# A change to a kernel

A Trainium2 kernel in raw Bass. Each change is traced through the code before it is run; then its result is given, and at the end why.

## The inputs

From the reference program:

~~~python
D_MODEL = 1024
BATCH = 1
SEQ = 512
DEPTH = 1
DEC_BATCH = 1
DEC_SEQ = 64
PAST_LEN = 256
CHUNK = 64
D_CONV = D_MODEL
CONV_A_WIDTH = 3
N_HEADS = 8
HEAD_K = 128
HEAD_V = 128
KEY_DIM = N_HEADS * HEAD_K
VAL_DIM = N_HEADS * HEAD_V
QKV_DIM = 2 * KEY_DIM + VAL_DIM
CONV_B_WIDTH = 4
D_FF = 4 * D_MODEL
N_ADA = 6
EPS = 1e-6
IN_SPLITS = (D_CONV, D_CONV, D_CONV, KEY_DIM, KEY_DIM, VAL_DIM, VAL_DIM, N_HEADS, N_HEADS, D_MODEL, D_MODEL)
D_IN = sum(IN_SPLITS)
kernel_name = 'hybrid_shortconv_gdn_stream_step'
_drawn_inputs = setup_inputs
def setup_inputs(seed: int = 0) -> dict:
    key = jax.random.key(seed)
    ks = jax.random.split(key, 32)
    nrm = lambda k, shape, s: jax.random.normal(k, shape, jnp.float32) * s
    L = DEPTH
    dt = jnp.exp(jax.random.uniform(ks[20], (L, N_HEADS), jnp.float32, np.log(1e-3), np.log(1e-1)))
    return {
        'x_prompt': nrm(ks[0], (BATCH, SEQ, D_MODEL), 1.0),
        'x_sample': nrm(ks[1], (DEC_BATCH, DEC_SEQ, D_MODEL), 1.0),
        'cache_conv_a': nrm(ks[2], (L, DEC_BATCH, CONV_A_WIDTH - 1, D_CONV), 1.0),
        'cache_conv_qkv': nrm(ks[3], (L, DEC_BATCH, CONV_B_WIDTH - 1, QKV_DIM), 1.0),
        'state_delta': nrm(ks[4], (L, DEC_BATCH, N_HEADS, HEAD_K, HEAD_V), 0.1),
        'c_prompt': nrm(ks[5], (BATCH, D_MODEL), 1.0),
        'c_sample': nrm(ks[6], (DEC_BATCH, D_MODEL), 1.0),
        'ada_w': nrm(ks[7], (L, D_MODEL, N_ADA * D_MODEL), D_MODEL ** -0.5),
        'ada_b': nrm(ks[8], (L, N_ADA * D_MODEL), 0.02),
        'norm1_g': 1.0 + nrm(ks[9], (L, D_MODEL), 0.02),
        'norm2_g': 1.0 + nrm(ks[10], (L, D_MODEL), 0.02),
        'w_in': nrm(ks[11], (L, D_MODEL, D_IN), D_MODEL ** -0.5),
        'conv_a_w': nrm(ks[12], (L, CONV_A_WIDTH, D_CONV), CONV_A_WIDTH ** -0.5),
        'conv_qkv_w': nrm(ks[13], (L, CONV_B_WIDTH, QKV_DIM), CONV_B_WIDTH ** -0.5),
        'a_log': jnp.log(jax.random.uniform(ks[14], (L, N_HEADS), jnp.float32, 1.0, 16.0)),
        'dt_bias': dt + jnp.log(-jnp.expm1(-dt)),
        'out_norm_g': 1.0 + nrm(ks[15], (L, HEAD_V), 0.02),
        'w_a_out': nrm(ks[16], (L, D_CONV, D_MODEL), D_CONV ** -0.5),
        'w_b_out': nrm(ks[17], (L, VAL_DIM, D_MODEL), VAL_DIM ** -0.5),
        'w_o': nrm(ks[18], (L, D_MODEL, D_MODEL), D_MODEL ** -0.5),
        'w_ff1': nrm(ks[19], (L, D_MODEL, D_FF), D_MODEL ** -0.5),
        'w_ff2': nrm(ks[21], (L, D_FF, D_MODEL), D_FF ** -0.5),
        'final_ada_w': nrm(ks[22], (D_MODEL, 2 * D_MODEL), D_MODEL ** -0.5),
        'final_ada_b': nrm(ks[23], (2 * D_MODEL,), 0.02),
        'final_norm_g': 1.0 + nrm(ks[24], (D_MODEL,), 0.02),
    }
def setup_inputs(seed=0):
    import zlib
    import numpy as np
    out = dict(_drawn_inputs(seed))
    spreads = {}
    factors = {'norm2_g': 4.569,
     'out_norm_g': 22.59,
     'final_norm_g': 28.458,
     'final_ada_b': 3.03,
     'cache_conv_a': 5.16}
    for name, (base, spread) in spreads.items():
        noise = np.random.default_rng([zlib.crc32(name.encode()), seed]).standard_normal(out[name].shape)
        drawn = base * np.exp(spread * noise) if base else spread * noise
        out[name] = __import__('jax').numpy.asarray(drawn.astype(out[name].dtype))
    for name, factor in factors.items():
        out[name] = (out[name] * factor).astype(out[name].dtype)
    return out
~~~

## The kernel

This version passes the check below. Parts that the changes do not touch are left out, as marked.

~~~python
import concourse.bass as bass
from concourse import mybir
from concourse.bass import ds
F32 = mybir.dt.float32
F32R = mybir.dt.float32r
ALU = mybir.AluOpType
ACT = mybir.ActivationFunctionType
P = 128
D = 1024
KT = D // P
TP, TS = 512, 64
T = TP + TS
HALF = T // 2
CH = 64
NCH = T // CH
H = 8
HP = H // 2
# ... lines 18 to 24 left out
N_QKV, N_MIX, N_TAIL, N_WA, N_WB, N_WO, N_FF = 0, 24, 56, 72, 80, 88, 96
N_ALL = 160
# ... lines 27 to 36 left out
class Chain:
    def __init__(self, eng, sem):
        self.eng, self.sem, self.n, self.base = eng, sem, 0, 0
    def link(self, ins):
        ins.then_inc(self.sem, 1)
        self.n += 1
        self.wait()
    def wait(self):
        self.eng.wait_ge(self.sem, self.base + self.n)
    def note(self, ins):
        ins.then_inc(self.sem, 1)
# ... lines 48 to 56 left out
def build(nc, t_in, t_out):
# ... lines 58 to 74 left out
    xT = sb("xT", [P, KT, T], at=r_x)
    a_hi = sb("a_hi", [P, KT, T], F32R)
    a_lo = sb("a_lo", [P, KT, T], F32R)
# ... lines 78 to 82 left out
    Q, K, V = qkv[:, 0:8, :], qkv[:, 8:16, :], qkv[:, 16:24, :]
    U = sb("U", [P, KT, T], at=r_u)
    b_hi = sb("b_hi", [P, KT, T], F32R, at=r_u)
    b_lo = sb("b_lo", [P, KT, T], F32R, at=r_v)
# ... lines 87 to 93 left out
    ones = sb("ones", [P, P])
# ... lines 95 to 102 left out
    c_act = sb("c_act", [P, KT, 2])
    mrow_l = sb("mrow_l", [P, 512], at=r_rows)
    tokv = sb("tokv", [P, NCH, 16])
    tails = sb("tails", [P, 2, (WB - 1) * NQKV + (WA - 1) * KT])
    bias = sb("bias", [P, 8])
# ... lines 108 to 110 left out
    acc = sb("acc", [P, 2, 584], at=r_acc)
# ... lines 112 to 133 left out
    mm = sb("mm", [P, 2, HP, CH], at=r_ds + 19456)
    kbe = sb("kbe", [P, HP, P], at=r_ds + 21504)
    kdt = sb("kdt", [P, HP, P], at=r_ds + 23552)
    vb = sb("vb", [P, HP, P], at=r_ds + 25600)
    st = sb("st", [P, H, P], at=r_ds + 27648)
    AS = 3
    ada_w = sb("ada_w", [P, AS, 2 * D], at=r_ds)
    rs = sb("rs", [P, 2, T], at=r_ds + 24576)
    og = [sb("og_0", [P, T], at=r_rows), sb("og_1", [P, T], at=r_ds + 29184)]
    rstd2 = sb("rstd2", [P, T], at=r_ds + 24576)
# ... lines 144 to 146 left out
    dp = nc.alloc_psum_tensor("dp", [P, 4, 512], F32)
    B0, B1, B2, B3 = (dp[:, i, :] for i in range(4))
    x_spill = nc.dram_tensor("x_spill", [P, KT, T], F32, kind="Internal").ap()
    names = """rows_in x_in ab_in s_in s_out pool_ready consts zeros_ready
        dve_own act_own pool_own
        vecs_t vecs_done xt_ready xt_done sq_done ss_all rstd_done t_done hi_split h_ready c_act ada0_used row_v row_a
        ada_rows ada_row_sb ada_t mod_done ada_used
        ab_split ab_hi_done ab_ready ab_rows tok_t tok_done spilled x_back_in
        w_hi_done w_lo_done tile_done bank_free
        pads_done tails_done acc_free conv_done qkv_done
        pc_sb ph_sb pb_sb prod_done u_done prod_free pads_a
# ... lines 158 to 164 stand in the diff
    raw_full = [nc.alloc_semaphore(f"w_raw_full{i}") for i in range(RAW)]
    ada_full = [nc.alloc_semaphore(f"ada_full{i}") for i in range(8)]
    late_full = [nc.alloc_semaphore(f"late_full{i}") for i in range(3)]
    A = t_in
    w_in, w_a, w_b, w_o = A["w_in"][0], A["w_a_out"][0], A["w_b_out"][0], A["w_o"][0]
    w_ff1, w_ff2 = A["w_ff1"][0], A["w_ff2"][0]
    def wt(w, col, row=0):
        return w.rearrange("(k p) n -> p k n", p=P)[:, ds(row, KT) if not isinstance(row, int) else slice(row, row + KT),
                                                    ds(col, P)]
    ada_v = A["ada_w"][0].rearrange("(k p) n -> p k n", p=P)
# ... lines 175 to 180 left out
    def _(sp):
# ... lines 182 to 199 left out
        for k in range(KT):
            sp.dma_start(ada0_w[:, k, :], ada_v[:, k, 0:2 * D]).then_inc(ada_full[k], 16)
        sp.wait_ge(S["zeros_ready"], 1)
        v = w_in.rearrange("(k p) n -> p k n", p=P)
        with nc.allow_non_contiguous_dma(reason="16 columns"):
            sp.dma_start(ab_raw[:, :, 0:8], v[:, :, C_AB:C_AB + 8]).then_inc(S["ab_in"], 16)
            sp.dma_start(ab_raw[:, :, 32:40], v[:, :, C_AB + 8:C_AB + 16]).then_inc(S["ab_in"], 16)
            sp.dma_start(bias[0:H, 0:1], A["dt_bias"].rearrange("l h -> h l")).then_inc(S["ab_in"], 16)
            sp.dma_start(bias[0:H, 1:2], A["a_log"].rearrange("l h -> h l")).then_inc(S["ab_in"], 16)
# ... lines 209 to 217 left out
        sp.dma_start(x_spill, xT[:, :, :]).then_inc(S["spilled"], 16)
# ... lines 219 to 227 left out
        def group8(n0, w, col=0, row=0):
            with sp.Fori(0, 2) as i:
                for j in range(4):
                    load(n0 + 4 * i + j, i + n0 // 4, j, wt(w, col + j * P + i * (4 * P), row))
# ... lines 232 to 234 left out
        sp.wait_ge(S["og_split"], 1 + KT)
# ... lines 236 to 249 left out
    def _(pool):
        ch = Chain(pool, S["pool_own"])
        ch.note(pool.memset(ones[:, :], 1.0))
# ... lines 253 to 257 left out
        ch.note(pool.memset(bias[:, :], 0.0))
        ch.link(pool.memset(ab_raw[:, :, :], 0.0))
        ch.link(pool.affine_select(out=ident[:, :], in_=ident[:, :], compare_op=ALU.not_equal, fill=1.0, base=0,
                                   pattern=[[-1, P]], channel_multiplier=1))
        pool.memset(bias[:, 2:3], EPS).then_inc(S["consts"], 1)
        pool.memset(bias[:, 3:4], -0.5 * 4.852030263919617).then_inc(S["consts"], 1)
        pool.memset(acc[:, 1, 576:584], 0.0).then_inc(S["zeros_ready"], 1)
        pool.memset(acc[:, 0, 0:1], 0.0).then_inc(S["acc_free"], 2)
        pool.memset(acc[:, 0, 1:2], 0.0).then_inc(S["tails_done"], 2)
        pool.memset(acc[:, 0, 2:3], 0.0).then_inc(S["o_free"], 1)
# ... lines 268 to 273 stand in the diff
            b, base = slice(64 * p, 64 * p + 64), 0
            ch.link(pool.affine_select(out=id64[b, :], in_=id64[b, :], compare_op=ALU.not_equal, fill=1.0,
                                       base=base, pattern=[[-1, CH]], channel_multiplier=1))
            ch.link(pool.affine_select(out=neg[b, :], in_=neg[b, :], compare_op=ALU.is_ge, fill=-1e30,
                                       base=base, pattern=[[1, CH]], channel_multiplier=-1))
        for l in range(LEVELS):
            s = 1 << l
            v = lvl[:, l, :].rearrange("p (g r) -> p g r", r=2 * s)
            ch.link(pool.memset(v[:, :, s:2 * s], -1.0))
            for p in range(2):
                b = slice(64 * p, 64 * p + 64)
                w = v[b, :, s:2 * s]
                ch.link(pool.affine_select(out=w, in_=w, compare_op=ALU.is_ge, fill=0.0, base=0,
                                           pattern=[[-2 * s, CH // (2 * s)], [0, s]], channel_multiplier=1))
                ch.link(pool.affine_select(out=w, in_=w, compare_op=ALU.is_ge, fill=0.0, base=s - 1,
                                           pattern=[[2 * s, CH // (2 * s)], [0, s]], channel_multiplier=-1))
        pool.memset(acc[:, 0, 6:7], 0.0).then_inc(S["pool_ready"], 1)
# ... lines 291 to 294 left out
        pool.wait_ge(S["h_ready"], KT)
        with pool.Fori(0, NQKV // 2) as i:
# ... lines 297 to 306 left out
        def pads(i):
# ... lines 308 to 311 left out
            pool.tensor_copy(acc[:, 0, 514:516], cache_a[:, i, :]).then_inc(S["pads_a"], 1)
        def tails_of(i):
            pool.wait_ge(S["prod_done"], i + 1)
            pool.tensor_copy(tails_a[:, 0, i, :], acc[:, 0, 512:514])
            pool.tensor_copy(tails_a[:, 1, i, :], acc[:, 0, 578:580]).then_inc(S["tails_done"], 1)
        def chunk_first(c):
            pool.wait_ge(S["s_done"], c + 1)
            cols = ds(c * CH, CH)
            pool.tensor_tensor(sq[:, 0], K[:, :, cols], K[:, :, cols], ALU.mult).then_inc(S["sq_ready"], 1)
            pool.tensor_tensor(sq[:, 1], Q[:, :, cols], Q[:, :, cols], ALU.mult).then_inc(S["sq_ready"], 1)
            pool.tensor_tensor(vc[:, :, :], V[:, :, cols], ones[:, 0:CH].unsqueeze(1).to_broadcast([P, H, CH]), ALU.mult)\
                .then_inc(S["vc_done"], 1)
        def chunk_blocks(c):
            pool.wait_ge(S["at_done"], c + 1)
            for l in range(LEVELS):
                if l == 3:
                    pool.wait_ge(S["mt_done"], c + 1)
                elif l > 3:
                    pool.wait_ge(S["p1_ready"], c * NEXP + (l - 3))
                m = lvl[:, l, :].unsqueeze(1).to_broadcast([P, HP, CH])
                pool.tensor_tensor(nb[:, l % 3], at_[:, :, :], m, ALU.mult).then_inc(S["nb_done"], 1)
        pool.wait_ge(S["conv_done"], NQKV)
        pool.wait_ge(S["acc_free"], NQKV + 2)
        with pool.Fori(0, KT) as i:
# ... lines 336 to 344 left out
        pool.wait_ge(S["s_done"], NCH + 1)
        pool.dma_start(t_out["s_s"][0, 0].rearrange("h k v -> k h v"), st[:, :, :]).then_inc(S["s_out"], 16)
        def ada_load(m):
            if m >= AS:
                pool.wait_ge(S["ada_used"], m - AS + 1)
# ... lines 350 to 364 stand in the diff
        for g, (cb, ca) in enumerate((("cq_p", "ca_p"), ("cq_s", "ca_s"))):
            pool.dma_start(t_out[cb][0, 0].rearrange("j (n p) -> (j n) p", p=P), tail_rows[g][0:nb_, :])\
                .then_inc(S["caches_out"], 16)
            pool.dma_start(t_out[ca][0, 0].rearrange("j (n p) -> (j n) p", p=P), tail_rows[g][nb_:nb_ + na_, :])\
                .then_inc(S["caches_out"], 16)
    @block.tensor
    def _(pe):
        T_ = nc.tensor
        def products(n, b, hi, lo, ready=None, start=0, k0=0, k1=KT):
            if k0 == 0:
                pe.wait_ge(S["w_lo_done"], n + 1)
                pe.wait_ge(S["bank_free"], n + 1)
            for k in range(k0, k1):
                if ready:
                    pe.wait_ge(S[ready], start + k + 1)
                for wp, ap in ((w_hi, hi), (w_hi, lo), (w_lo, hi)):
                    for h in range(2):
                        last = T_.matmul(gp[:, 2 * b + h, 0:HALF], wp[:, b, k, :],
                                         ap[:, k, h * HALF:(h + 1) * HALF],
                                         start=(k == 0 and wp is w_hi and ap is hi),
                                         stop=(k == KT - 1 and wp is w_lo))
            if k1 == KT:
                last.then_inc(S["tile_done"], 1)
        def ada(r, bank, weights, wait):
            for k in range(KT):
                wait(k)
# ... lines 391 to 397 stand in the diff
            n = min(P, NVEC - g * P)
            last = T_.transpose(B0[:, g * P:g * P + n], vrows[0:n, g, :], ident[0:n, 0:n])
        last.then_inc(S["vecs_t"], 1)
        pe.wait_ge(S["x_in"], 32)
        pe.wait_ge(S["vecs_done"], 1)
        def sums(f, name, a, b, n=0):
            pe.wait_ge(S[name], n + f + 1)
            for h, bank in enumerate((a, b)):
                last = T_.matmul(bank[:, 0:HALF], ones[:, :], acc[:, f % 2, h * HALF:(h + 1) * HALF],
                                 start=(f == 0), stop=(f == KT - 1))
            last.then_inc(S["ss_all"], 1)
        for f in range(KT):
# ... lines 410 to 412 left out
            for t in range(4):
                T_.transpose(gp[:, 2 * b, t * P:(t + 1) * P], x_tok[:, t, f * P:(f + 1) * P], ident[:, :])
            T_.transpose(gp[:, 2 * b + 1, 0:TS], x_tok[0:TS, 4, f * P:(f + 1) * P], ident[0:TS, 0:TS])\
                .then_inc(S["xt_ready"], 1)
            if f:
                sums(f - 1, "sq_done", B0, B3)
        sums(KT - 1, "sq_done", B0, B3)
        pe.wait_ge(S["c_act"], 1)
        pe.wait_ge(S["ada_row_sb"], 1)
        ada(0, B1, lambda k: ada0_w[:, k, :], lambda k: pe.wait_ge(ada_full[k], 16))
        def ada_columns(bank, src, n):
            pe.wait_ge(S["ada_row_sb"], n)
            for s in range(4):
                last = T_.transpose(bank[:, s * P:(s + 1) * P], src[:, s * P:(s + 1) * P], ident[:, :])
            last.then_inc(S["ada_t"], 1)
        ada_columns(B2, mrow, 2)
        pe.wait_ge(S["ab_split"], 1)
        pe.wait_ge(S["mod_done"], 1)
        for k in range(KT):
            pe.wait_ge(S["h_ready"], k + 1)
            for wp, ap in ((ab_hi, a_hi), (ab_hi, a_lo), (ab_lo, a_hi)):
                for h, bank in enumerate((B1, B2)):
                    last = T_.matmul(bank[0:CH, 0:HALF], wp[:, k, :], ap[:, k, h * HALF:(h + 1) * HALF],
                                     start=(k == 0 and wp is ab_hi and ap is a_hi),
                                     stop=(k == KT - 1 and wp is ab_lo))
        last.then_inc(S["ab_ready"], 1)
        with pe.Fori(0, NQKV // 4) as i:
            for j in range(4):
                products(4 * i + j, j % 2, a_hi, a_lo)
# ... lines 442 to 444 left out
        for c in range(NCH):
            for p in range(2):
                sel = ident[:, :].rearrange("p (q r) -> p q r", q=4)[:, :, p:H:2]
                last = T_.matmul(B2[64 * p:64 * p + 64, 16 * c:16 * c + 16], rows[:, c * CH:(c + 1) * CH], sel,
# ... lines 449 to 455 stand in the diff
                for h in range(H):
                    last = T_.matmul(bank[:, h * CH:(h + 1) * CH], ident[:, q + h:q + h + 1].to_broadcast([P, P]),
                                     rows[:, ds(c * CH, CH)], start=True, stop=True)
            last.then_inc(S["bc_ready"], 1)
        def squares(c):
            pe.wait_ge(S["o_free"], c + 1)
            for g, bank in enumerate((B0, B1)):
                pe.wait_ge(S["sq_ready"], 2 * c + g + 1)
                last = T_.matmul(bank[:, :], ones[:, :], sq[:, g], start=True, stop=True)
            last.then_inc(S["ss_ready"], 1)
        def turn(c):
            pe.wait_ge(S["kq_done"], c + 1)
            pe.wait_ge(S["vc_done"], c + 1)
            for hp in range(HP):
                T_.transpose(B0[:, hp * P:(hp + 1) * P], kq[:, 0, 2 * hp:2 * hp + 2, :].rearrange("p h i -> p (h i)"), ident[:, :])
            for hp in range(HP):
                last = T_.transpose(B1[:, hp * P:(hp + 1) * P], vc[:, 2 * hp:2 * hp + 2, :].rearrange("p h i -> p (h i)"), ident[:, :])
            last.then_inc(S["tr_ready"], 1)
            pe.wait_ge(S["dd_done"], c + 1)
            for p, hp, h, b in heads:
                last = T_.matmul(B2[b, hp * P:(hp + 1) * P], kq[:, 0, h, :], kq[:, :, h, :], start=True, stop=True)
# ... lines 477 to 507 left out
        def w_product(c):
            pe.wait_ge(S["m_done"], (c + 1) * NEXP)
            pe.wait_ge(S["tokmul_done"], c + 1)
            for p, hp, h, b in heads:
                bank = (B0, B1)[p]
# ... lines 513 to 524 left out
        def o_product(c):
            pe.wait_ge(S["vn_done"], c + 1)
            pe.wait_ge(S["qd_done"], c + 1)
            for p, hp, h, b in heads:
                bank = (B0, B1)[p]
# ... lines 530 to 532 left out
            for p, hp, h, b in heads:
                bank = (B2, B3)[p]
# ... lines 535 to 572 left out
            v_product(c)
            part(29, 30)
            o_product(c)
            part(30, 32)
# ... lines 577 to 585 stand in the diff
                    products(n0 + 4 * i + j, j % 2, hi, lo, ready, start)
                    if between and j % 2 == 0:
# ... lines 588 to 624 stand in the diff
        for g in range(2):
            T_.transpose(dp[0:nt, 2 + g, 0:P], tails[:, g, :], ident[:, :]).then_inc(S["tail_t"], 1)
        pe.wait_ge(S["yo_done"], KT)
        for t in range(5):
# ... lines 629 to 631 left out
            for f in range(KT):
                last = T_.transpose(gp[0:rows_n, 2 * (t % 2) + f // 4, (f % 4) * P:(f % 4 + 1) * P],
# ... lines 634 to 636 left out
    def _(act):
        AC = nc.scalar.activation
        ch = Chain(act, S["act_own"])
# ... lines 640 to 642 left out
        def bank(b):
            return gp[:, 2 * b:2 * b + 2, 0:HALF]
# ... lines 645 to 647 left out
        for g, name in enumerate(("c_p", "c_s")):
            a0 = VEC[name][0]
            last = AC(c_act[:, :, g], vecs[:, a0:a0 + KT], ACT.Silu)
        last.then_inc(S["c_act"], 1)
        for f in range(KT):
# ... lines 653 to 655 left out
            AC(xT[:, f, TP:T], gp[:, 2 * b + 1, 0:TS], ACT.Copy).then_inc(S["xt_done"], 1)
            act.wait_ge(S["xt_done"], f + 1)
            if f >= 2:
                act.wait_ge(S["ss_all"], f - 1)
            else:
                act.wait_ge(S["pool_ready"], 1)
            AC(acc[:, b, 0:T], xT[:, f, :], ACT.Square).then_inc(S["sq_done"], 1)
        def rstd(out, banks, name, n, scale):
            act.wait_ge(S[name], n)
            for h, bk in enumerate(banks):
                ch.note(AC(out[:, h * HALF:(h + 1) * HALF], bk[:, 0:HALF], ACT.Ln, bias=bias[:, 2:3], scale=scale))
            ch.wait()
            return AC(out[:, :], out[:, :], ACT.Exp, scale=-0.5)
        rstd(rstd1[:, :], (B0, B3), "ss_all", KT, 1.0 / D).then_inc(S["rstd_done"], 1)
        def ada_rows(bk, dst, n, r):
            act.wait_ge(S["ada0_used"] if r == 0 else S["ada_used"], n)
            AC(dst[:, :], bk[:, :], ACT.Copy).then_inc(S["ada_row_sb"], 1)
# ... lines 673 to 675 left out
        for f in range(KT):
            act.wait_ge(S["t_done"], f + 1)
            AC(a_hi[:, f, :], xp[:, f % 2, 0:T], ACT.Copy).then_inc(S["hi_split"], 1)
# ... lines 679 to 689 left out
        AC(bias[0:H, 5:6], bias[0:H, 4:5], ACT.Copy, scale=-1.0).then_inc(S["row_a"], 1)
# ... lines 691 to 696 left out
        with act.Fori(0, NQKV // 4) as i:
            for j in range(4):
# ... lines 699 to 703 left out
                AC(xp[:, b, 6 + TP:6 + T], gp[:, 2 * b + 1, TP - HALF:HALF], ACT.Copy).then_inc(S["bank_free"], 1)
# ... lines 705 to 707 left out
                AC(qkv[:, n, TP:T], acc[:, b, TP + 3:T + 3], ACT.Silu).then_inc(S["acc_free"], 1)
        def free(n, group, j):
            w_split(n + 2, group + (j + 2) // 4, (j + 2) % 4)
        def evac(n, b, out, func=ACT.Copy, scale=1.0, also=None, value=0):
# ... lines 712 to 714 left out
            AC(halves(out), bank(b), func, scale=scale).then_inc(S["bank_free"], 1)
        def chunk_norms(c):
            act.wait_ge(S["bc_ready"], c + 1)
            AC(eg[:, :, :], B2.rearrange("p (h i) -> p h i", h=H), ACT.Exp).then_inc(S["eg_done"], 1)
# ... lines 719 to 723 left out
            AC(sq[:, 1], sq[:, 1], ACT.Exp, scale=-0.5, bias=bias[:, 3:4]).then_inc(S["rkq_done"], 1)
            act.wait_ge(S["dd_done"], c + 1)
            AC(dec[:, :, :], dec[:, :, :], ACT.Exp).then_inc(S["dec_done"], 1)
        def step_copy(c, l):
            act.wait_ge(S["p1_ready"], c * NEXP + l)
            AC(p1[:, :, :], B3[:, 0:HP * CH].rearrange("p (h i) -> p h i", h=HP), ACT.Copy).then_inc(S["p1_done"], 1)
        def chunk_out(c):
# ... lines 731 to 735 left out
            AC(vn[:, :, :], B3.rearrange("p (h v) -> p h v", h=HP), ACT.Copy).then_inc(S["vn_done"], 1)
# ... lines 737 to 740 left out
            last.then_inc(S["o_free"], 1)
        act.wait_ge(S["spilled"], 16)
        act.wait_ge(S["tails_done"], NQKV + 2)
        with act.Fori(0, KT) as i:
# ... lines 745 to 759 left out
            evac(n0 + 3, 1, xT[:, i, :])
# ... lines 761 to 763 left out
        act.wait_ge(S["kq_done"], NCH)
        act.wait_ge(S["vc_done"], NCH)
        for j in range(4):
            n, t = N_TAIL + j, j // 2
# ... lines 768 to 774 left out
            if j == 2:
                chunk_out(KT)
        for t in range(2):
            act.wait_ge(S["bank_free"], N_TAIL + 4 + 2)
# ... lines 779 to 785 stand in the diff
                    evac(n, 0, V[:, t, :], ACT.Silu)
                    free(n, 14 + i, j)
                    AC(xT[:, t, :], xT[:, t, :], ACT.Tanh, scale=0.5).then_inc(S["ga_done"], 1)
# ... lines 789 to 794 stand in the diff
            AC(a_hi[:, t, :], U[:, t, :], ACT.Copy).then_inc(S["u_hi"], 1)
        def o_norm(i):
            act.wait_ge(S["oss_ready"], i + 1)
            for e in range(2):
                for h in range(2):
                    ch.note(AC(rs[:, e, h * HALF:(h + 1) * HALF], dp[:, 2 * e + h, 0:HALF], ACT.Ln,
                               bias=bias[:, 2:3], scale=1.0 / P))
            ch.wait()
            AC(rs[:, :, :], rs[:, :, :], ACT.Exp, scale=-0.5).then_inc(S["rs_done"], 1)
        def og_hi(t, e):
            act.wait_ge(S["og_done"], t + 1)
            AC(b_hi[:, t, :], og[e][:, :], ACT.Copy).then_inc(S["og_hi"], 1)
        act.wait_ge(S["u_split"], KT)
        with act.Fori(0, 2) as i:
            ch.loop(i, 8)
            for j in range(4):
                n, b = N_WA + 4 * i + j, j % 2
                evac(n, b, xp[:, b, 0:T], scale=0.5, also="tmp_free", value=4 * i + j + 1)
                free(n, 18 + i, j)
                if j % 2 == 0:
                    o_norm(2 * i + j // 2)
                else:
# ... lines 817 to 823 stand in the diff
                evac(n, b, xp[:, b, 0:T], scale=0.5, also="tmp_free", value=8 + 4 * i + j + 1)
                free(n, 20 + i, j)
                act.wait_ge(S["y_done"], 4 * i + j + 1)
                AC(a_hi[:, 4 * i + j, :], acc[:, b, 0:T], ACT.Copy).then_inc(S["y_hi"], 1)
        ada_rows(B2, mrow_l, 2 * KT, 2)
# ... lines 829 to 847 stand in the diff
                    n, b, t = n0 + 4 * i + j, j % 2, 4 * i + j
                    evac(n, b, xp[:, b, 0:T], also="tmp_free", value=n - N_WA + 1)
                    free(n, n0 // 4 + i, j)
                    act.wait_ge(S["tmp_free"], n - N_WA + 3)
                    AC(f_hi[q % 2][:, t, :], acc[:, b, 0:T], ACT.Copy).then_inc(S["f_hi_done"], 1)
        def ff2(q, n0):
            with act.Fori(0, 2) as i:
                for j in range(4):
                    n, b = n0 + 4 * i + j, j % 2
# ... lines 857 to 862 stand in the diff
        for t in range(KT):
            n, b = N_ALL - KT + t, t % 2
# ... lines 865 to 872 stand in the diff
            AC(tail_rows[g][0:nt, :], dp[0:nt, 2 + g, 0:P], ACT.Copy).then_inc(S["tail_sb"], 1)
        for t in range(5):
            rn = P if t < 4 else TS
            act.wait_ge(S["yt_ready"], t + 1)
# ... lines 877 to 879 left out
    def _(dve):
        V_ = nc.vector
        TT, TS_, STT = V_.tensor_tensor, V_.tensor_scalar, V_.scalar_tensor_tensor
        ch = Chain(dve, S["dve_own"])
        GR = ((0, slice(0, TP)), (1, slice(TP, T)))
        def lo_split(n, j):
            dve.wait_ge(S["w_hi_done"], n + 1)
            TT(w_lo[:, j % 2, :, :], w_raw[:, j, :, :], w_hi[:, j % 2, :, :].bitcast(F32), ALU.subtract)\
                .then_inc(S["w_lo_done"], 1)
        dve.wait_ge(S["vecs_t"], 1)
        V_.tensor_copy(vecs[:, :], B0[:, 0:NVEC]).then_inc(S["vecs_done"], 1)
        dve.wait_ge(S["vecs_done"], 1)
        V_.memset(B1, 0.0).then_inc(S["ada_row_sb"], 1)
        def columns(r, bk, bias_name, b0):
            dve.wait_ge(S["ada_t"], r + 1)
            a0 = VEC[bias_name][0] + b0
            src = bk.rearrange("p (s j q) -> p j s q", s=4, j=4)[:, :, :, 0:2]
            bs = vecs[:, a0:a0 + 16].rearrange("p (j s) -> p j s", j=4).unsqueeze(3).to_broadcast([P, 4, 4, 2])
            return TT(mod[:, r].rearrange("p (j s) g -> p j s g", j=4), src, bs, ALU.add)
        def scale_of(k, r, b0, gname):
            a0 = VEC[gname][0]
            g = vecs[:, a0:a0 + KT].unsqueeze(2).to_broadcast([P, KT, 2])
            ch.link(TS_(scales[:, k], mod[:, r, b0:b0 + KT, :], 1.0, None, ALU.add))
            return TT(scales[:, k], scales[:, k], g, ALU.mult)
        ch.link(columns(0, B2, "ada_b", 0))
        scale_of(0, 0, KT, "norm1_g").then_inc(S["mod_done"], 1)
        dve.wait_ge(S["mod_done"], 1)
        dve.wait_ge(S["rstd_done"], 1)
        dve.wait_ge(S["ab_hi_done"], 1)
        TT(ab_lo[:, :, :], ab_raw[:, :, :], ab_hi[:, :, :].bitcast(F32), ALU.subtract).then_inc(S["ab_split"], 1)
        def modulate(f, rstd, k, r, b0):
            t = xp[:, f % 2, 0:T]
            if f >= 2:
                dve.wait_ge(S["h_ready"], k * KT + f - 1)
# ... lines 914 to 918 left out
        def low(f, n):
            dve.wait_ge(S["hi_split"], n + f + 1)
            TT(a_lo[:, f, :], xp[:, f % 2, 0:T], a_hi[:, f, :].bitcast(F32), ALU.subtract).then_inc(S["h_ready"], 1)
# ... lines 922 to 928 left out
        for j in range(2):
            lo_split(j, j)
        dve.wait_ge(S["h_ready"], KT)
        ch.link(V_.memset(xp[:, :, 0:3], 0.0))
        dve.wait_ge(S["row_a"], 1)
        ch.note(V_.memset(cmask[0:H, :], 1.0))
        ch.link(STT(ab_sp[0:CH, :], ab_sb[0:CH, :], 0.0, ab_e[0:CH, :], ALU.max, ALU.add))
        ch.note(V_.memset(cmask[0:H, :].rearrange("p (c i) -> p c i", i=CH)[:, :, 0:1], 0.0))
        TS_(row_g[0:H, :], ab_sp[0:H, :], bias[0:H, 5:6], None, ALU.mult).then_inc(S["row_v"], 1)
        dve.wait_ge(S["row_v"], 1)
        ch.wait()
        ch.link(V_.tensor_tensor_scan(rows[0:H, :], cmask[0:H, :], row_g[0:H, :], 0.0, ALU.mult, ALU.add))
        rv = rows[0:H, :].rearrange("p (c i) -> p c i", i=CH)
        TT(row_g[0:H, :].rearrange("p (c i) -> p c i", i=CH), rv[:, :, CH - 1:CH].to_broadcast([H, NCH, CH]), rv,
           ALU.subtract).then_inc(S["row_v"], 1)
        dve.wait_ge(S["row_a"], 2)
        TT(rows[96:96 + H, :], row_e[0:H, :], row_b[0:H, :], ALU.mult).then_inc(S["ab_rows"], 1)
        c0 = VEC["conv_qkv_w"][0]
        cw = vecs[:, c0:c0 + WB * NQKV].rearrange("p (j n) -> p j n", j=WB)
        W = TP + 3 + TS
        with dve.Fori(0, NQKV // 4) as i:
            ch.loop(i, 12)
# ... lines 951 to 956 stand in the diff
                for tap in range(1, WB):
                    ins = STT(acc[:, b, 0:W], xp[:, b, tap:tap + W], cw[:, tap, ds(n, 1)], acc[:, b, 0:W],
                              ALU.mult, ALU.add)
                    if tap < WB - 1:
# ... lines 961 to 967 stand in the diff
        dve.wait_ge(S["ab_rows"], 1)
        dve.wait_ge(S["row_a"], 3)
        V_.memset(st[:, :, :], 0.0).then_inc(S["s_done"], 1)
        dve.wait_ge(S["tok_done"], 1)
        V_.memset(bias[:, 7:8], 0.0).then_inc(S["u_done"], 1)
        par = [(p, slice(64 * p, 64 * p + 64)) for p in range(2)]
        def tok(c, q, n):
            return tokv[:, c, 4 * q:4 * q + 4].unsqueeze(2).to_broadcast([P, HP, n])
        def chunk_decay(c):
            dve.wait_ge(S["eg_done"], c + 1)
            v2 = B2.rearrange("p (h e i) -> p e h i", h=HP, e=2)
            v3 = B3.rearrange("p (h e i) -> p e h i", h=HP, e=2)
            for p, b in par:
                ch.note(TT(dec[b], v2[b, p], tok(c, 0, CH)[b], ALU.subtract))
            ch.wait()
            TT(dec[:, :, :], dec[:, :, :], neg[:, :].unsqueeze(1).to_broadcast([P, HP, CH]), ALU.add)\
                .then_inc(S["dd_done"], 1)
            dve.wait_ge(S["rkq_done"], c + 1)
            cols = ds(c * CH, CH)
            TT(kq[:, 0], K[:, :, cols], sq[:, 0], ALU.mult)
            TT(kq[:, 1], Q[:, :, cols], sq[:, 1], ALU.mult).then_inc(S["kq_done"], 1)
# ... lines 989 to 994 left out
        def chunk_tokens(c):
            dve.wait_ge(S["tr_ready"], c + 1)
            TT(qd[:, :, :], kq[:, 1], eg[:, :, :], ALU.mult).then_inc(S["qd_done"], 1)
# ... lines 998 to 1000 left out
            TT(qkt[:, :, :], v[:, :, 1, :], dec[:, :, :], ALU.mult).then_inc(S["at_done"], 1)
# ... lines 1002 to 1004 left out
            TT(vb[:, :, :], v_v, tok(c, 1, P), ALU.mult).then_inc(S["tokmul_done"], 1)
            dve.wait_ge(S["nb_done"], c * LEVELS + 1)
            TT(mm[:, 1], nb[:, 0], id64[:, :].unsqueeze(1).to_broadcast([P, HP, CH]), ALU.add).then_inc(S["mt_done"], 1)
            dve.wait_ge(S["m0_ready"], c + 1)
            V_.tensor_copy(mm[:, 0], B3[:, 0:HP * CH].rearrange("p (h i) -> p h i", h=HP)).then_inc(S["m0_done"], 1)
# ... lines 1010 to 1017 left out
        def state(c):
            dve.wait_ge(S["ds_ready"], c + 1)
            for h in range(H):
                hp, bk = h // 2, (B2, B3)[h % 2]
# ... lines 1022 to 1027 left out
        with dve.Fori(0, KT) as i:
# ... lines 1029 to 1038 left out
            TT(acc[:, 0, 4 + TP:4 + T], xp[:, 0, TP:T], xp[:, 1, TP:T], ALU.mult).then_inc(S["prod_done"], 1)
# ... lines 1040 to 1043 left out
            ch.link(STT(acc[:, 1, 0:WM], acc[:, 0, 1:1 + WM], caw[:, 1, ds(i, 1)], acc[:, 1, 0:WM], ALU.mult, ALU.add))
            step_add(i, 3)
            STT(acc[:, 1, 0:WM], acc[:, 0, 2:2 + WM], caw[:, 2, ds(i, 1)], acc[:, 1, 0:WM], ALU.mult, ALU.add)\
# ... lines 1047 to 1050 left out
            TT(U[:, i, 0:TP], acc[:, 1, 0:TP], xp[:, 0, 0:TP], ALU.mult)
            TT(U[:, i, TP:T], acc[:, 1, TP + 2:T + 2], xp[:, 0, TP:T], ALU.mult).then_inc(S["u_done"], 1)
            lo_split(n0 + 4, 0)
            step_add(i, 5)
            state(i)
            lo_split(n0 + 5, 1)
            ch.end(KT)
        chunk_decay(KT)
        lo_split(N_TAIL + 2, 2)
        chunk_tokens(KT)
        step_add(KT, 1)
        lo_split(N_TAIL + 3, 3)
        for l in (2, 3, 4):
            step_add(KT, l)
        lo_split(N_TAIL + 4, 0)
        step_add(KT, 5)
# ... lines 1067 to 1075 stand in the diff
        og_g = vec("out_g")
        with dve.Fori(0, 2) as i:
            ch.loop(i, 4)
            for j in range(4):
                t, b = 4 * i + j, j % 2
                n = N_WA + t
                dve.wait_ge(S["bank_free"], n + 1 + 2)
# ... lines 1083 to 1089 stand in the diff
                    for e in range(2):
                        STT(og[e][:, :], og[e][:, :], og_g, V[:, t + e, :], ALU.mult, ALU.mult)\
                            .then_inc(S["og_done"], 1)
                else:
                    for e in range(2):
                        dve.wait_ge(S["og_hi"], t + e)
# ... lines 1096 to 1107 stand in the diff
                n = N_WB + t
                dve.wait_ge(S["bank_free"], n + 1 + 2)
                ins = STT(acc[:, b, 0:T], K[:, t, :], 1.0, xp[:, b, 0:T], ALU.add, ALU.mult)
                ins.then_inc(S["tmp_free"], 1)
                dve.wait_ge(S["tmp_free"], 2 + KT + t + 1)
                TT(acc[:, b, 0:T], acc[:, b, 0:T], xT[:, t, :], ALU.add).then_inc(S["y_done"], 1)
# ... lines 1114 to 1124 stand in the diff
            for g, c in GR:
# ... lines 1126 to 1137 stand in the diff
                    n, b, t = n0 + 4 * i + j, j % 2, 4 * i + j
                    dve.wait_ge(S["bank_free"], n + 1 + 2)
                    STT(acc[:, b, 0:T], xp[:, b, 0:T], 0.0, xp[:, b, 0:T], ALU.max, ALU.mult).then_inc(S["tmp_free"], 1)
                    lo_split(n + 2, (j + 2) % 4)
                    dve.wait_ge(S["f_hi_done"], KT * q + t + 1)
                    TT(f_lo[q % 2][:, t, :], acc[:, b, 0:T], f_hi[q % 2][:, t, :].bitcast(F32), ALU.subtract)\
                        .then_inc(S["f_split"], 1)
        def add_residual(t, b):
            for g, c in GR:
                last = STT(xT[:, t, c], xp[:, b, c], mod_c(t, g), xT[:, t, c], ALU.mult, ALU.add)
            return last
        def mod_c(t, g):
            return mod[:, 2, ds(t + KT, 1), g] if not isinstance(t, int) else mod[:, 2, t + KT:t + KT + 1, g]
        def ff2(q, n0):
            with dve.Fori(0, 2) as i:
                for j in range(4):
                    n, b, t = n0 + 4 * i + j, j % 2, 4 * i + j
# ... lines 1155 to 1164 stand in the diff
            dve.wait_ge(S["bank_free"], n + 1 + 2)
# ... lines 1166 to 1171 stand in the diff
            t = xp[:, f % 2, 0:T]
            if f >= 2:
                dve.wait_ge(S["yo_done"], f - 1)
            ch.link(TT(t, xT[:, f, :], rstd2[:, :], ALU.mult))
            for g, c in GR:
                last = TS_(y_fm[:, f, c], xp[:, f % 2, c], scales[:, 2, f, g:g + 1], mod[:, 3, f, g:g + 1],
                           ALU.mult, ALU.add)
            last.then_inc(S["yo_done"], 1)
    block.__exit__(None, None, None)
_INS = ["x_prompt", "x_sample", "cache_conv_a", "cache_conv_qkv", "state_delta", "c_prompt", "c_sample", "ada_w",
        "ada_b", "norm1_g", "norm2_g", "w_in", "conv_a_w", "conv_qkv_w", "a_log", "dt_bias", "out_norm_g",
        "w_a_out", "w_b_out", "w_o", "w_ff1", "w_ff2", "final_ada_w", "final_ada_b", "final_norm_g"]
_OUTS = [("y_p", (1, TP, D)), ("y_s", (1, TS, D)),
         ("ca_p", (1, 1, WA - 1, D)), ("cq_p", (1, 1, WB - 1, 3 * D)), ("s_p", (1, 1, H, P, P)),
         ("ca_s", (1, 1, WA - 1, D)), ("cq_s", (1, 1, WB - 1, 3 * D)), ("s_s", (1, 1, H, P, P))]
# ... lines 1187 to 1202 left out
~~~

## The check

Each version is built for the chip and then run in the instruction-level simulator with its race detector on. The run must end, and the outputs must be finite and agree with the reference within bounds. A version can fail by a data race, a semaphore race, a deadlock, NaN or inf, wrong values, a read of memory that it has not written, or a refusal by the build. The simulator fills memory that was never written with NaN and refuses most reads of bytes that still belong to an earlier tile.

## Change 1, to the kernel above

~~~diff
--- before.py
+++ after.py
@@ -158,7 +158,7 @@
         o_free s_done sq_ready bc_ready ss_ready eg_done rkq_done kq_done vc_done dd_done dec_done decb_done
         tr_ready kkqk_ready tokmul_done at_done nb_done mt_done m0_ready m0_done p1_ready p1_done x_ready m_done
         wt_ready nw_done vn_ready vn_done o_ready o_done ds_ready qd_done
-        z_done ga_done u_hi u_split tmp_sb tmp_free osq_done oss_ready rs_done og_done og_hi og_split
+        added squared z_done ga_done u_hi u_split tmp_sb tmp_free osq_done oss_ready rs_done og_done og_hi og_split
         t2_done y_done y_hi y_split x1_done sq2_done f_done f_hi_done f_split
         caches_out yo_done yt_ready yt_done out_done tail_t tail_sb""".split()
     S = {n: nc.alloc_semaphore(n) for n in names}
@@ -268,6 +268,7 @@
         pool.memset(acc[:, 0, 3:4], 0.0).then_inc(S["tmp_free"], 2)
         pool.memset(acc[:, 0, 4:5], 0.0).then_inc(S["og_split"], 1)
         pool.memset(acc[:, 0, 5:6], 0.0).then_inc(S["prod_free"], 1)
+        pool.memset(acc[:, 0, 8:9], 0.0).then_inc(S["rs_done"], 1)
         pool.memset(acc[:, 0, 7:8], 0.0).then_inc(S["bank_free"], 2)
         pool.wait_ge(S["bank_free"], 2)
         for p in range(2):
@@ -350,15 +351,16 @@
             r, k = 1 + m // KT, m % KT
             src = ada_v[:, k, 2 * D * r:2 * D * (r + 1)] if r < 3 else fin_v[:, k, :]
             pool.dma_start(ada_w[:, m % AS, :], src).then_inc(late_full[m % AS], 16)
+        pool.wait_ge(S["o_free"], NCH + 2)
+        for m in range(KT + AS):
+            ada_load(m)
         pool.wait_ge(S["s_out"], 32)
-        pool.wait_ge(S["o_free"], NCH + 1)
-        for m in range(AS):
-            ada_load(m)
-        with pool.Fori(0, HP) as i:
-            pool.wait_ge(S["og_split"], 2 * i + 1)
-            pool.tensor_tensor(acc[:, :, 0:T], Q[:, ds(2 * i, 2), :], Q[:, ds(2 * i, 2), :], ALU.mult)\
+        for i in range(HP):
+            if i:
+                pool.wait_ge(S["oss_ready"], i)
+            pool.tensor_tensor(acc[:, :, 0:T], Q[:, 2 * i:2 * i + 2, :], Q[:, 2 * i:2 * i + 2, :], ALU.mult)\
                 .then_inc(S["osq_done"], 1)
-        for m in range(AS, 3 * KT):
+        for m in range(KT + AS, 3 * KT):
             ada_load(m)
         pool.wait_ge(S["tail_sb"], 2)
         nb_, na_ = (WB - 1) * NQKV, (WA - 1) * KT
@@ -391,7 +393,7 @@
                 for j in range(4):
                     last = T_.matmul(bank[32 * j:32 * j + 2, :], c_act[:, k, :],
                                      weights(k)[:, 512 * j:512 * j + 512], start=(k == 0), stop=(k == KT - 1))
-                last.then_inc(S["ada_used"] if r else S["ada0_used"], 1)
+                last.then_inc(S["ada0_used"], 1)
         pe.wait_ge(S["rows_in"], 16 * 13)
         pe.wait_ge(S["consts"], 1)
         for g in range(3):
@@ -449,7 +451,7 @@
                                  start=True, stop=True)
         last.then_inc(S["tok_t"], 1)
         pe.wait_ge(S["tok_done"], 1)
-        heads = [(p, hp, 2 * hp + p, slice(64 * p, 64 * p + 64)) for p in range(2) for hp in range(HP)]
+        heads = [(p, hp, 2 * hp + p, slice(64 * p, 64 * p + 64)) for hp in range(HP) for p in range(2)]
         def bcast(c):
             pe.wait_ge(S["s_done"], c + 1)
             for q, bank in ((0, B2), (32, B3)):
@@ -577,9 +579,27 @@
         with pe.Fori(0, KT) as i:
             mixed(N_MIX + 4 * i, i, None)
         mixed(N_TAIL, KT, None)
-        with pe.Fori(1, KT // 2) as i:
+        def ada_late(r, k):
+            m = KT * (r - 1) + k
+            if k == 0:
+                pe.wait_ge(S["ada_row_sb"], 2 * r + 1)
+            pe.wait_ge(late_full[m % AS], 16 * (m // AS + 1))
             for j in range(4):
-                products(N_TAIL + 4 * i + j, j % 2, a_hi, a_lo)
+                last = T_.matmul(B2[32 * j:32 * j + 2, :], c_act[:, k, :], ada_w[:, m % AS, 512 * j:512 * j + 512],
+                                 start=(k == 0), stop=(k == KT - 1))
+            last.then_inc(S["ada_used"], 1)
+        for n in range(N_TAIL + 4, N_WA):
+            products(n, n % 2, a_hi, a_lo)
+            if n < N_TAIL + 4 + KT:
+                ada_late(1, n - N_TAIL - 4)
+            elif n == N_WA - 2:
+                ada_columns(B3, mrow_l, 4)
+        def total(name, n):
+            pe.wait_ge(S[name], n)
+            for h, bank in enumerate((B0, B1)):
+                last = T_.matmul(bank[:, 0:HALF], ones[:, :], acc[:, 0, h * HALF:(h + 1) * HALF],
+                                 start=True, stop=True)
+            last.then_inc(S["ss_all"], 1)
         def group8(n0, hi, lo, ready=None, start=0, between=None):
             with pe.Fori(0, 2) as i:
                 for j in range(4):
@@ -588,37 +608,32 @@
                         between(2 * i + j // 2)
         def o_sums(i):
             pe.wait_ge(S["osq_done"], i + 1)
+            pe.wait_ge(S["rs_done"], i + 1)
             for e in range(2):
                 for h in range(2):
                     last = T_.matmul(dp[:, 2 * e + h, 0:HALF], ones[:, :], acc[:, e, h * HALF:(h + 1) * HALF],
                                      start=True, stop=True)
             last.then_inc(S["oss_ready"], 1)
         group8(N_WA, a_hi, a_lo, "u_split", 0, o_sums)
-        def ada_late(r):
-            pe.wait_ge(S["ada_row_sb"], 2 * r + 1)
-            ada(r, B2, lambda k: ada_w[:, (KT * (r - 1) + k) % AS, :],
-                lambda k: pe.wait_ge(late_full[(KT * (r - 1) + k) % AS],
-                                     16 * ((KT * (r - 1) + k) // AS + 1)))
-            ada_columns(B3, mrow_l, 2 * r + 2)
-        ada_late(1)
-        group8(N_WB, b_hi, b_lo, "og_split", 1)
-        ada_late(2)
-        pe.wait_ge(S["mod_done"], 3)
+        for k in range(KT):
+            products(N_WB + k, k % 2, b_hi, b_lo, "og_split", 1)
+            ada_late(2, k)
         for n in range(N_WO, N_WO + KT):
             products(n, n % 2, a_hi, a_lo, "y_split", 0)
-            if n > N_WO:
-                sums(n - N_WO - 1, "sq2_done", B0, B1)
-        sums(KT - 1, "sq2_done", B0, B1)
-        ada_late(3)
-        group8(N_FF, a_hi, a_lo, "h_ready", KT)
+            if n == N_WO + 1:
+                ada_columns(B3, mrow_l, 6)
+        total("sq2_done", 1)
+        for k in range(KT):
+            products(N_FF + k, k % 2, a_hi, a_lo, "h_ready", KT)
+            ada_late(3, k)
         for q in range(3):
             group8(N_FF + 8 + 16 * q, a_hi, a_lo)
+            if q == 0:
+                ada_columns(B3, mrow_l, 8)
             group8(N_FF + 16 + 16 * q, f_hi[q % 2], f_lo[q % 2], "f_split", KT * q)
         for n in range(N_ALL - KT, N_ALL):
             products(n, n % 2, f_hi[1], f_lo[1], "f_split", KT * 3)
-            if n > N_ALL - KT:
-                sums(n - (N_ALL - KT) - 1, "sq2_done", B0, B1, KT)
-        sums(KT - 1, "sq2_done", B0, B1, KT)
+        total("sq2_done", 2)
         nt = (WB - 1) * NQKV + (WA - 1) * KT
         pe.wait_ge(S["mod_done"], 4)
         pe.wait_ge(S["tails_done"], 2 + NQKV + KT)
@@ -779,7 +794,7 @@
             AC(V[:, t, :], V[:, t, :], ACT.Silu).then_inc(S["z_done"], 1)
             AC(K[:, t, :], K[:, t, :], ACT.Tanh, scale=0.5)
             AC(xT[:, t, :], xT[:, t, :], ACT.Tanh, scale=0.5).then_inc(S["ga_done"], 1)
-        with act.Fori(1, KT // 2) as i:
+        def tail4(i):
             for j in range(4):
                 n, t = N_TAIL + 4 * i + j, 2 * i + j // 2
                 if j % 2 == 0:
@@ -789,6 +804,10 @@
                 else:
                     evac(n, 1, K[:, t, :], ACT.Tanh, scale=0.5)
                     free(n, 14 + i, j)
+        with act.Fori(1, KT // 2 - 1) as i:
+            tail4(i)
+        ada_rows(B2, mrow_l, KT, 1)
+        tail4(KT // 2 - 1)
         act.wait_ge(S["tile_done"], N_WA)
         act.wait_ge(S["u_done"], KT + 1)
         for t in range(KT):
@@ -817,7 +836,6 @@
                     og_hi(4 * i + j - 1, 0)
                     og_hi(4 * i + j, 1)
             ch.end(2)
-        ada_rows(B2, mrow_l, KT, 1)
         with act.Fori(0, 2) as i:
             for j in range(4):
                 n, b = N_WB + 4 * i + j, j % 2
@@ -829,19 +847,18 @@
         def squared(t, n, m):
             act.wait_ge(S["tmp_free"], n - N_WA + 3)
             if t >= 2:
-                act.wait_ge(S["ss_all"], m + t - 1)
-            AC(acc[:, t % 2, 0:T], xT[:, t, :], ACT.Square).then_inc(S["sq2_done"], 1)
+                act.wait_ge(S["added"], m * (KT - 1) + t - 1)
+            AC(acc[:, min(t, 1), 0:T], xT[:, t, :], ACT.Square).then_inc(S["squared"], 1)
         act.wait_ge(S["y_split"], KT)
         for t in range(KT):
             n, b = N_WO + t, t % 2
             evac(n, b, xp[:, b, 0:T], also="tmp_free", value=16 + t + 1)
             free(n, 22 + t // 4, t % 4)
-            squared(t, n, KT)
-        rstd(rstd2[:, :], (B0, B1), "ss_all", 2 * KT, 1.0 / D).then_inc(S["rstd_done"], 1)
+            squared(t, n, 0)
+        rstd(rstd2[:, :], (B0, B1), "ss_all", KT + 1, 1.0 / D).then_inc(S["rstd_done"], 1)
         for f in range(KT):
             act.wait_ge(S["t_done"], KT + f + 1)
             AC(a_hi[:, f, :], xp[:, f % 2, 0:T], ACT.Copy).then_inc(S["hi_split"], 1)
-        ada_rows(B2, mrow_l, 3 * KT, 3)
         def ff1(q, n0):
             with act.Fori(0, 2) as i:
                 for j in range(4):
@@ -857,6 +874,7 @@
                     evac(n, b, xp[:, b, 0:T], also="tmp_free", value=n - N_WA + 1)
                     free(n, n0 // 4 + i, j)
         ff1(0, N_FF)
+        ada_rows(B2, mrow_l, 3 * KT, 3)
         for q in range(3):
             ff1(q + 1, N_FF + 8 + 16 * q)
             ff2(q, N_FF + 16 + 16 * q)
@@ -865,8 +883,8 @@
             evac(n, b, xp[:, b, 0:T], also="tmp_free", value=n - N_WA + 1)
             if n + 2 < N_ALL:
                 free(n, n // 4, n % 4)
-            squared(t, n, 2 * KT)
-        rstd(rstd2[:, :], (B0, B1), "ss_all", 3 * KT, 1.0 / D).then_inc(S["rstd_done"], 1)
+            squared(t, n, 1)
+        rstd(rstd2[:, :], (B0, B1), "ss_all", KT + 2, 1.0 / D).then_inc(S["rstd_done"], 1)
         for g in range(2):
             nt = (WB - 1) * NQKV + (WA - 1) * KT
             act.wait_ge(S["tail_t"], g + 1)
@@ -951,6 +969,7 @@
             for j in range(4):
                 n, b = 4 * i + j, j % 2
                 dve.wait_ge(S["bank_free"], n + 1 + 2)
+                lo_split(n + 2, (j + 2) % 4)
                 dve.wait_ge(S["pads_done"], n + 1)
                 dve.wait_ge(S["acc_free"], n + 1)
                 ch.link(TS_(acc[:, b, 0:W], xp[:, b, 0:W], cw[:, 0, ds(n, 1)], None, ALU.mult))
@@ -961,7 +980,6 @@
                         ch.link(ins)
                     else:
                         ins.then_inc(S["conv_done"], 1)
-                lo_split(n + 2, (j + 2) % 4)
             ch.end(NQKV // 4)
         dve.wait_ge(S["tok_t"], 1)
         V_.tensor_copy(tokv[:, :, :], B2[:, 0:NCH * 16].rearrange("p (c q) -> p c q", q=16)).then_inc(S["tok_done"], 1)
@@ -1067,9 +1085,14 @@
         dve.wait_ge(S["s_in"], 16)
         state(KT)
         lo_split(N_TAIL + 5, 1)
-        with dve.Fori(1, KT // 2) as i:
+        V_.memset(B2, 0.0).then_inc(S["ada_row_sb"], 1)
+        with dve.Fori(1, KT // 2 - 1) as i:
             for j in range(4):
                 lo_split(N_TAIL + 4 * i + j + 2, (j + 2) % 4)
+        for j in range(4):
+            lo_split(N_WA - 4 + j + 2, (j + 2) % 4)
+            if j == 2:
+                columns(1, B3, "ada_b", 16).then_inc(S["mod_done"], 1)
         for t in range(KT):
             dve.wait_ge(S["u_hi"], t + 1)
             TT(a_lo[:, t, :], U[:, t, :], a_hi[:, t, :].bitcast(F32), ALU.subtract).then_inc(S["u_split"], 1)
@@ -1083,7 +1106,7 @@
                 STT(xT[:, t, :], xT[:, t, :], 1.0, xp[:, b, 0:T], ALU.add, ALU.mult).then_inc(S["tmp_free"], 1)
                 lo_split(n + 2, (j + 2) % 4)
                 if j % 2 == 0:
-                    dve.wait_ge(S["rs_done"], 2 * i + j // 2 + 1)
+                    dve.wait_ge(S["rs_done"], 2 * i + j // 2 + 2)
                     for e in range(2):
                         ch.note(TT(og[e][:, :], Q[:, t + e, :], rs[:, e, :], ALU.mult))
                     ch.wait()
@@ -1096,12 +1119,9 @@
                         TT(b_lo[:, t - 1 + e, :], og[e][:, :], b_hi[:, t - 1 + e, :].bitcast(F32), ALU.subtract)\
                             .then_inc(S["og_split"], 1)
             ch.end(2)
-        def late(r, bk, name, b0):
-            return columns(r, bk, name, b0)
         dve.wait_ge(S["oss_ready"], HP)
-        dve.wait_ge(S["rs_done"], HP)
+        dve.wait_ge(S["rs_done"], HP + 1)
         V_.memset(B2, 0.0).then_inc(S["ada_row_sb"], 1)
-        late(1, B3, "ada_b", 16).then_inc(S["mod_done"], 1)
         with dve.Fori(0, 2) as i:
             for j in range(4):
                 t, b = 4 * i + j, j % 2
@@ -1114,11 +1134,18 @@
                 lo_split(n + 2, (j + 2) % 4)
                 dve.wait_ge(S["y_hi"], t + 1)
                 TT(a_lo[:, t, :], acc[:, b, 0:T], a_hi[:, t, :].bitcast(F32), ALU.subtract).then_inc(S["y_split"], 1)
-        V_.memset(B2, 0.0).then_inc(S["ada_row_sb"], 1)
-        ch.link(late(2, B3, "ada_b", 32))
-        scale_of(1, 2, 0, "norm2_g").then_inc(S["mod_done"], 1)
-        dve.wait_ge(S["mod_done"], 3)
+        dve.wait_ge(S["mod_done"], 2)
         dve.wait_ge(S["x_back_in"], 16)
+        def add_square(t, m):
+            if t:
+                dve.wait_ge(S["squared"], KT * m + t + 1)
+                ins = TT(acc[:, 0, 0:T], acc[:, 0, 0:T], acc[:, 1, 0:T], ALU.add)
+                ins.then_inc(S["added"], 1)
+                if t == KT - 1:
+                    dve.wait_ge(S["added"], (m + 1) * (KT - 1))
+                    V_.memset(bias[:, 6:7], 0.0).then_inc(S["sq2_done"], 1)
+                else:
+                    dve.wait_ge(S["added"], m * (KT - 1) + t)
         for t in range(KT):
             n, b = N_WO + t, t % 2
             dve.wait_ge(S["bank_free"], n + 1 + 2)
@@ -1126,12 +1153,15 @@
                 last = STT(xT[:, t, c], xp[:, b, c], mod[:, 1, t, g:g + 1], x_back[:, t, c], ALU.mult, ALU.add)
             last.then_inc(S["tmp_free"], 1)
             lo_split(n + 2, (n + 2) % 4)
+            add_square(t, 0)
+            if t == 2:
+                ch.link(columns(2, B3, "ada_b", 32))
+                scale_of(1, 2, 0, "norm2_g").then_inc(S["mod_done"], 1)
+                dve.wait_ge(S["mod_done"], 3)
+                V_.memset(B2, 0.0).then_inc(S["ada_row_sb"], 1)
         dve.wait_ge(S["rstd_done"], 2)
         dve.wait_ge(S["tmp_free"], 2 + 3 * KT)
-        V_.memset(B2, 0.0).then_inc(S["ada_row_sb"], 1)
         norm(rstd2, 1, 1, KT)
-        ch.link(late(3, B3, "final_b", 0))
-        scale_of(2, 3, KT, "final_g").then_inc(S["mod_done"], 1)
         def ff1(q, n0):
             with dve.Fori(0, 2) as i:
                 for j in range(4):
@@ -1155,10 +1185,12 @@
                     dve.wait_ge(S["bank_free"], n + 1 + 2)
                     add_residual(t, b).then_inc(S["tmp_free"], 1)
                     lo_split(n + 2, (j + 2) % 4)
-        dve.wait_ge(S["mod_done"], 4)
         ff1(0, N_FF)
         for q in range(3):
             ff1(q + 1, N_FF + 8 + 16 * q)
+            if q == 0:
+                ch.link(columns(3, B3, "final_b", 0))
+                scale_of(2, 3, KT, "final_g").then_inc(S["mod_done"], 1)
             ff2(q, N_FF + 16 + 16 * q)
         for t in range(KT):
             n, b = N_ALL - KT + t, t % 2
@@ -1166,6 +1198,7 @@
             add_residual(t, b).then_inc(S["tmp_free"], 1)
             if n + 2 < N_ALL:
                 lo_split(n + 2, (n + 2) % 4)
+            add_square(t, 1)
         dve.wait_ge(S["rstd_done"], 3)
         dve.wait_ge(S["tmp_free"], 2 + 11 * KT)
         for f in range(KT):
~~~

### Trace

1. The diff, hunk by hunk.
 - Names: semaphores `added` and `squared`.
 - Pool start: `acc[:, 0, 8:9]` memset raises `rs_done` by 1.
 - Pool late part: `o_free` wait goes from `NCH + 1` to `NCH + 2`; `ada_load(0..10)` moves ahead of the `s_out` wait; the `osq_done` loop is unrolled and gated on `oss_ready`.
 - PE `ada`: always raises `ada0_used`.
 - PE `heads`: order becomes hp-major.
 - PE tail: `ada_late(r, k)` is spread over products (B2, `ada_w`, `late_full`, `ada_used`); `total` replaces the late `sums` (B0, B1).
 - PE `o_sums`: new `rs_done` wait; the WB, WO and FF loops are unrolled.
 - ACT: `tail4`, moved `ada_rows`, `squared` through `squared`/`added`, new `ss_all` counts.
 - DVE: `lo_split` moves earlier in the conv loop; B2 memsets and `columns` move; `rs_done` counts go up by 1; `add_square` is added.

2. `rs_done`. Pool gives 1 and `o_norm(i)` gives one per i. `o_sums(0)` waits 1 (the memset) and `o_sums(i)` waits i+1, so the previous `rs` reads of all four dp banks are over. DVE waits `2 * i + j // 2 + 2`: first 2, last 5, matching 1+4. `HP + 1` = 5 also matches. Closed by those counts.

3. Pool `o_free`. Does the count reach `NCH + 2`? T = 512 + 64 = 576 and CH = 64, so NCH = 9 and the wait asks for 11. Printed increments: `pool.memset(acc[:, 0, 2:3], 0.0).then_inc(S["o_free"], 1)` gives 1, and `last.then_inc(S["o_free"], 1)` ends `chunk_out(c)` with 1 per chunk. Chunks are 0..7 from the `act.Fori(0, KT)` loop and 8 from `chunk_out(KT)`. Total: 1 + 9 = 10. The loop's own `chunk_out` call is in left-out lines, so a cross-check is needed.

4. Cross-check through `squares(c)`: `pe.wait_ge(S["o_free"], c + 1)`. c = 0 needs 1, the memset. c = 1 needs 2, one from `chunk_out(0)`. c = 8 needs 9, after `chunk_out(7)`. Then `chunk_out(8)` brings 10. An extra increment before chunk 8 would let `squares` overwrite B0 and B1 while the previous chunk's output is still being read, so the passing protocol has one per chunk. The old wait `NCH + 1` = 10 is exactly this final value. The diff adds no `then_inc` on `o_free`: its only new Pool increment goes to `rs_done`. On the printed lines the semaphore stops at 10 and the wait for 11 is never met.

5. What hangs behind it? Pool is stopped before `for m in range(KT + AS): ada_load(m)`, so no `late_full` increment occurs. PE after `products(60, 0, ...)` enters `ada_late(1, 0)`. It passes `ada_row_sb` >= 3 (DVE's memset of B2 after `state(KT)`), then waits `late_full[0]` >= 16 for ever. ACT stops once it needs tiles beyond those PE finishes, and at the latest at `ada_rows(B2, mrow_l, KT, 1)`, needing `ada_used` 8. DVE then lacks `w_hi_done`. No other engine issues loads into `ada_w`, so nothing breaks the stall.

6. Could the early loads have been the fault instead? `ada_w` covers `r_ds` bytes 0 to 24576, including `mm`, `kbe` and part of `kdt`; `st` begins at 27648. Pool already waits `s_done` >= `NCH + 1` before the `s_s` store, and that follows the last state update. The store's source and `ada_w` do not overlap, so moving the `s_out` wait after the loads is sound by placement. `rs` and `og_1`, which do overlap `st`, are still behind `osq_done`, which follows `s_out` >= 32.

7. `ada_late` order, had Pool proceeded. Loads m = 0..10 wait `ada_used` up to 10 - 3 + 1 = 8, and PE supplies 8 during n = 60..67, before `o_sums` needs `osq_done`. Slot waits `16 * (m // AS + 1)` match `m % AS`. `ada_rows` for r = 1 sits before `tail4(3)`, whose first tile is n = 68, after `ada_late(1, 7)` at n = 67. `ada_columns(B3, mrow_l, 4)` at n = 70 follows. `ada_row_sb` runs 3, 4 (r = 1), 5, 6 (r = 2), 7, 8 (r = 3), matching `2 * r + 1` and the 4, 6, 8. No second cycle here.

8. `heads`. Within each p, hp still runs 0..3. In the printed products the p values use either different banks, `(B0, B1)[p]` or `(B2, B3)[p]`, or partitions 0-63 against 64-127 of B2. The Trainium skill's PSUM page says that clears and bits act per bank and 32-partition quadrant, so interleaving p changes no printed product. The left-out products (477 to 507, 513 to 524, 530 to 532, 535) cannot be checked.

9. Conv `lo_split(n + 2, ...)` now precedes the tap work. It waits `w_hi_done` >= n + 3. ACT's split for n + 2 is in left-out lines 699 to 707. If it sat after ACT's wait for `conv_done` of n, this would be an earlier cycle; the printed lines do not decide it. Either reading ends in waiting, not in wrong data.

10. `add_square`. t = 1 needs `squared` 2 and adds slot 1 into slot 0. ACT at t = 2 waits `added` 1 before reusing slot 1; t = 7 waits 6. DVE ends with `added` 7 and raises `sq2_done` to 1. The second round counts from `KT * m` = 8 and `m * 7`. `total` gives `ss_all` 9 and 10, equal to `KT + 1` and `KT + 2`. `bias[:, 6:7]` is a legal SBUF memset target for DVE. Closed by these values.

11. Weighing. The unmet `o_free` count is certain on every schedule and is met at the start of Pool's late loads, before any of the relocated late arithmetic. The conv reordering could only stall sooner. A hidden additional `o_free` increment after chunk 8 is the sole escape, and the exact old constant speaks against it. The forecast is a hang: Pool waits for `o_free` 11 with 10 available, and PE waits for `late_full[0]`.

Verdict before the run: it deadlocks (chance of passing: 8 in 100).

### Result

The version deadlocked.

~~~text
DeadlockException: Deadlock detected!
simulate(): machine quiescent with 22 timeline(s) still parked — deadlock:
  The program has branches, so an instruction said to be still to come may never run.
  Core 0: PL is stuck at I-1071 (DMACopy, kernel.py:353): o_free (Sem154) is 10 and must be >= 11. Everything found on this core that adds to it has run; ACT I-7174 (Activation, kernel.py:755) is the last in program order.
  Core 0: DVE is stuck at I-8757 (TensorTensor, kernel.py:905): w_hi_done (Sem138) is 63 and must be >= 64. ACT I-7213 (Activation, kernel.py:657) adds 1 on each pass of its loop, and ACT is stuck in that loop at I-10247; 57 more instructions would add to it.
  Core 0: SP is stuck at I-10137 (FusedRegOps, just before kernel.py:214): w_lo_done (Sem139) is 63 and must be >= 64. DVE I-8753 (TensorTensor, kernel.py:905) adds 1 on each pass of its loop, and DVE is stuck in that loop at I-8757; 57 more instructions would add to it.
  Core 0: PE is stuck at I-2548 (Matmult, kernel.py:588):
~~~

## Trying a fix

Steps 3 to 5 found this fault. The message confirms it: Pool is stuck at I-1071, `kernel.py:353`, with `o_free` 10 where `NCH + 2` asks for 11. DVE (`w_hi_done`) and SP (`w_lo_done`) stop at 63 of 64 behind it; PE's line is cut. The wait needs `NCH + 1`.

~~~diff
--- before.py
+++ after.py
@@ -352,5 +352,5 @@
             src = ada_v[:, k, 2 * D * r:2 * D * (r + 1)] if r < 3 else fin_v[:, k, :]
             pool.dma_start(ada_w[:, m % AS, :], src).then_inc(late_full[m % AS], 16)
-        pool.wait_ge(S["o_free"], NCH + 2)
+        pool.wait_ge(S["o_free"], NCH + 1)
         for m in range(KT + AS):
             ada_load(m)
~~~

Ten is the initial memset plus nine chunk outputs, so Pool proceeds exactly when the last output has been copied; `s_done` at `NCH + 1` already places the loads after the last state update. The early loads end before `st`. What was never run is everything after: spread `ada_late`, `add_square`, and the third late group running beside the first `ff1`, whose buffer places are left out. The printed counts agree, so a pass is likely. Chance of passing: 87 in 100.

The patched version failed with a data race.

~~~text
RaceCondition: Single-core race (core 0)
WRITE(og_0_117) without proper synchronization with prior op READ(og_0_117) which is DVE instruction #546, but this WRITE is only synchronized with DVE instructions through #543.
Prior Instruction I-8856 : DVE TensorTensor out=[dt.float32r@b_lo_58_set:R[DVE_tmp_8859][[4608, 128], [1, 576]]] in=[dt.float32@og_0_117_set:[[576, 128], [1, 576]], dt.float32@b_hi_57_set:R[DVE_tmp_8857][[4608, 128], [1, 576]]] op=AluOpType.subtract  update:S[og_split]++1
Current Instruction I-8884 : DVE TensorTensor out=[dt.float32@og_0_117_set:[[576, 128], [1, 576]]] in=[dt.float32@qkv_55_set:R[DVE_tmp_8885][[13824, 128], [1, 576]], dt.float32@rs_116_set:[[1152, 128], [1, 576]]] op=AluOpType.mult  update:S[dve_own]++1
~~~

### A second try, on top of the first

The `o_free` fault is gone; the race now shown was hidden behind it. DVE I-8856, the `b_lo` subtract, reads `og_0` and raises `og_split`. DVE I-8884, the `Q` times `rs` product of a later even `j`, overwrites `og_0` while synchronized only through #543, not #546. Before the change Pool waited `og_split` >= `2 * i + 1` before each `osq_done`, and that order reached DVE through `oss_ready` and `rs_done`. Change 1 replaced it by `oss_ready`, which covers only `acc`. At even t, Pool's memset and t earlier subtracts make `og_split` t + 1. DVE has to wait for that count before it rewrites `og`. Placed on DVE, the wait orders both `og` tiles and leaves Pool's squares free, as the change intended; restoring Pool's wait would undo that.

~~~diff
--- before.py
+++ after.py
@@ -1108,4 +1108,5 @@
                 if j % 2 == 0:
                     dve.wait_ge(S["rs_done"], 2 * i + j // 2 + 2)
+                    dve.wait_ge(S["og_split"], t + 1)
                     for e in range(2):
                         ch.note(TT(og[e][:, :], Q[:, t + e, :], rs[:, e, :], ALU.mult))
~~~

At t = 0, 2, 4, 6 the wait asks for 1, 3, 5, 7, all raised by earlier instructions, so it cannot deadlock, and it covers both reads. ACT's `rs` rewrite stays ordered by `og_done`, Pool's `acc` rewrite by `oss_ready`. The remaining risk is later code not yet run: `add_square`, and `ada_late(3, k)` with `mrow_l` beside the first `ff1`, where overlaid buffers are left out. The printed counts and waits agree there. Chance of passing: 84 in 100.

The patched version passed the check.

The run confirms that `og_split` >= t + 1 closes the race and that the late code completes; the patched version was not run on a chip. The two patches together cure both faults; the wait added by the second holds DVE only for its own earlier subtracts. The forecast puts `mrow_l` "beside the first `ff1`", but ACT runs `ada_rows(B2, mrow_l, 3 * KT, 3)` after `ff1(0, N_FF)`.

## Why change 1 failed

A wait above the total of all increments that can reach its semaphore is never met; that is plain arithmetic from the code. Before the change the constant was exactly that total, reached only after the last `chunk_out`.

A chip would hang too: the Trainium skill's page on debugging hangs names an unsatisfiable semaphore wait as a usual cause.

The second fault follows another rule: under the check's race detector, an engine that rewrites a tile has to be ordered after its own earlier reads of it, by a wait or an explicit drain of its own or by a chain of waits through other engines. Here the chain began at a wait on Pool and ended at DVE, so dropping it on Pool removed an order between two DVE instructions.

The trace in hindsight. The forecast was right. Steps 3 and 4 decided it. Step 1 has one slip that does not touch the verdict: it lists the WO and FF loops as newly unrolled, but the WO loop was already a plain Python loop, and of the FF loops only the one at `N_FF` is newly unrolled. Step 4 inferred one increment per chunk from the `squares` protocol because the call inside the loop is left out; the message settles it at 10. Step 9's doubt about the moved `lo_split` in the conv loop is settled as well: the failing version got past that loop. Steps 7, 8 and 10 deal with code that the patched version ran to the end without a deadlock or a race, the left-out products of step 8 included. The trace did not ask what else Pool's dropped `og_split` wait had ordered: step 1 notes the new gate on `oss_ready` but not the loss of the old one, and step 2 checks the counts of `rs_done` but not whether `og` may be rewritten before the earlier `b_lo` reads finish. The second run showed that race.

To carry over. When a change raises the constant of a semaphore wait, add up every increment that can reach that semaphore, including the seeding one, and compare the total with the new constant. When a change drops a wait, follow the order that it passed on to other engines, and check each rewrite that relied on it.
